# A change to a kernel

A Trainium2 kernel in raw Bass. Each change is traced through the code before it is run; then its result is given, and at the end why.

## The inputs

From the reference program:

~~~python
D_MODEL = 1024
BATCH = 1
SEQ = 512
DEPTH = 1
DEC_BATCH = 8
DEC_SEQ = 16
PAST_LEN = 512
CHUNK = 64
N_HEADS = 8
N_KV_HEADS = 2
HEAD_DIM = 64
GROUP = N_HEADS // N_KV_HEADS
ATT_WIDTH = N_HEADS * HEAD_DIM
KV_WIDTH = N_KV_HEADS * HEAD_DIM
N_IDX_HEADS = 8
IDX_DIM = 64
MAX_TOPK = 256
Q_BLOCK = 128
N_BUCKETS = 32
MAX_DISTANCE = 128
RW_HEADS = 8
RW_HEAD = 64
RW_WIDTH = RW_HEADS * RW_HEAD
DECAY_LORA = 64
AAA_LORA = 64
GATE_LORA = 128
GN_EPS = 64e-5
D_FF = 4 * D_MODEL
NORM_EPS = 1e-6
NEG = -1e30
RW_SPLITS = (RW_WIDTH, RW_WIDTH, RW_WIDTH, DECAY_LORA, AAA_LORA, GATE_LORA)
RW_COLS = sum(RW_SPLITS)
IN_SPLITS = (ATT_WIDTH, KV_WIDTH, KV_WIDTH, N_IDX_HEADS * IDX_DIM, IDX_DIM, N_IDX_HEADS,
             RW_COLS, D_MODEL, D_MODEL)
IN_COLS = sum(IN_SPLITS)
kernel_name = "dsa_rwkv7_gated_streaming_step"
_drawn_inputs = setup_inputs
def setup_inputs(seed: int = 0) -> dict:
    key = jax.random.key(seed)
    keys = iter(jax.random.split(key, 40))
    def nrm(shape, scale):
        return scale * jax.random.normal(next(keys), shape, jnp.float32)
    def unif(shape, lo, hi):
        return jax.random.uniform(next(keys), shape, jnp.float32, lo, hi)
    D = D_MODEL
    return {
        "x_prompt": nrm((BATCH, SEQ, D), 1.0),
        "x_sample": nrm((DEC_BATCH, DEC_SEQ, D), 1.0),
        "cache_k": nrm((DEPTH, DEC_BATCH, PAST_LEN, N_KV_HEADS, HEAD_DIM), 1.0),
        "cache_v": nrm((DEPTH, DEC_BATCH, PAST_LEN, N_KV_HEADS, HEAD_DIM), 1.0),
        "cache_kidx": nrm((DEPTH, DEC_BATCH, PAST_LEN, IDX_DIM), 1.0),
        "state_wkv": nrm((DEPTH, DEC_BATCH, RW_HEADS, RW_HEAD, RW_HEAD), 0.1),
        "state_shift": nrm((DEPTH, DEC_BATCH, 1, RW_COLS), 1.0),
        "rel_bias": nrm((N_BUCKETS, N_HEADS), 0.5),
        "norm1_g": 1.0 + nrm((DEPTH, D), 0.02),
        "w_in": nrm((DEPTH, D, IN_COLS), D ** -0.5),
        "w_att_out": nrm((DEPTH, ATT_WIDTH, D), ATT_WIDTH ** -0.5),
        "mu_shift": unif((DEPTH, RW_COLS), 0.0, 1.0),
        "w0": unif((DEPTH, RW_WIDTH), -6.0, 0.0),
        "w_decay_up": nrm((DEPTH, DECAY_LORA, RW_WIDTH), 0.1),
        "a0": nrm((DEPTH, RW_WIDTH), 0.1),
        "w_a_up": nrm((DEPTH, AAA_LORA, RW_WIDTH), AAA_LORA ** -0.5),
        "w_g_up": nrm((DEPTH, GATE_LORA, RW_WIDTH), GATE_LORA ** -0.5),
        "k_k": 0.85 + nrm((DEPTH, RW_WIDTH), 0.02),
        "k_a": 1.0 + nrm((DEPTH, RW_WIDTH), 0.02),
        "r_k": nrm((DEPTH, RW_HEADS, RW_HEAD), 0.1),
        "lnx_w": 1.0 + nrm((DEPTH, RW_WIDTH), 0.02),
        "lnx_b": nrm((DEPTH, RW_WIDTH), 0.01),
        "w_rw_out": nrm((DEPTH, RW_WIDTH, D), RW_WIDTH ** -0.5),
        "w_out": nrm((DEPTH, D, D), D ** -0.5),
        "norm2_g": 1.0 + nrm((DEPTH, D), 0.02),
        "w_ff1": nrm((DEPTH, D, D_FF), D ** -0.5),
        "w_ff2": nrm((DEPTH, D_FF, D), D_FF ** -0.5),
        "norm_f_g": 1.0 + nrm((D,), 0.02),
    }
def setup_inputs(seed=0):
    import zlib
    import numpy as np
    out = dict(_drawn_inputs(seed))
    spreads = {}
    factors = {'k_k': 8.388,
     'k_a': 2.899,
     'lnx_w': 8.0,
     'lnx_b': 46.39,
     'norm2_g': 3.243,
     'norm_f_g': 9.666,
     'rel_bias': 3.666}
    for name, (base, spread) in spreads.items():
        noise = np.random.default_rng([zlib.crc32(name.encode()), seed]).standard_normal(out[name].shape)
        drawn = base * np.exp(spread * noise) if base else spread * noise
        out[name] = __import__('jax').numpy.asarray(drawn.astype(out[name].dtype))
    for name, factor in factors.items():
        out[name] = (out[name] * factor).astype(out[name].dtype)
    return out
~~~

## The kernel

This version passes the check below. Parts that the changes do not touch are left out, as marked.

~~~python
from contextlib import ExitStack
import numpy as np
import concourse.bass as bass
from concourse import mybir
from concourse.alu_op_type import AluOpType as ALU
F32 = mybir.dt.float32
F32R = mybir.dt.float32r
BF16 = mybir.dt.bfloat16
ACT = mybir.ActivationFunctionType
D, SEQ, NB, DSEQ, PAST = 1024, 512, 8, 16, 512
TS = NB * DSEQ
T = SEQ + TS
# ... lines 13 to 18 stand in the diff
LK = PAST + DSEQ
DFF = 4 * D
TOPK_P, TOPK_S = min(256, SEQ // 4), min(256, LK // 4)
NEG = -1e30
TAKEN = -3e38
EPS, GN_EPS = 1e-6, 64e-5
# ... lines 25 to 50 left out
LINE = 768
MASK_AT = [0, 128, 384, 768, 1280]
# ... lines 53 to 77 left out
def constants():
    i, j = np.arange(P)[:, None], np.arange(P)[None, :]
    c = {}
    c["ident"] = (i == j) * 1.0
# ... lines 82 to 89 left out
CONST_1 = ("ident", "mean_d", "head_sum", "head_mean", "reset")
def e_constants():
    s, t = np.arange(P)[:, None] % HD, np.arange(HD)[None, :]
    out = []
    for block in (HD, DSEQ):
        same = s // block == t // block
# ... lines 96 to 102 left out
E_LT, E_PAIRT, E_MERGE, E_IDENT = 0, 4 * HD, 5 * HD, 10 * HD
# ... lines 104 to 111 left out
def phase(n):
    order = RW_AT[2:] + TILE_Q[1:]
    return divmod(order.index(n), 3) if n in order else (-1, 0)
TILE_AT = [NT - 1] + list(range(NT - 1))
def merges(i):
# ... lines 117 to 122 stand in the diff
    return x.rearrange("p (o c) -> p o c", o=1).to_broadcast([x.shape[0], n, x.shape[1]])
def bias_onehot():
    rel = np.arange(LINE) - LINE_0
    return np.array([[1.0 if bucket(int(r)) == b else 0.0 for r in rel] for b in range(32)])
def spread_masks():
# ... lines 128 to 132 left out
class Lane:
    def __init__(self, eng, own):
        self.eng, self.own, self.counts, self.last = eng, own, {}, None
    def __call__(self, ins, signal=None):
        sem = signal if signal is not None else self.own
        if isinstance(sem, tuple):
            ins.then_inc(sem[0], 1)
            self.last = sem
# ... lines 141 to 144 left out
        self.last = (sem, self.counts[key])
    def settle(self):
        if self.last is not None:
            self.eng.wait_ge(*self.last)
def build(nc, dram):
    base = (nc.sbuf_base + 63) // 64 * 64
    KI = 1024
    def at(name, kib, shape, dt=F32):
        return nc.alloc_sbuf_tensor_at(name, shape, dt, offset=base + int(kib * KI))
# ... lines 154 to 160 left out
    ar = at("ar", 56, [P, 4, NT, 2, P])
# ... lines 162 to 181 left out
    ident, mean_d, head_sum, head_mean = (const1[:, n * P:(n + 1) * P] for n in range(4))
# ... lines 183 to 192 left out
    wi = at("wi", C0 + 12.25, [P, NT, NH])
# ... lines 194 to 200 left out
    W0 = 153
# ... lines 202 to 212 left out
    e1 = at("e1", W0 + 36.75, [P, T])
    sq = at("sq", W0 + 39.25, [P, 2, T])
    rstd = at("rstd", W0 + 44.25, [P, T])
    sq_sum = at("sq_sum", W0 + 31.75, [P, T])
    onehot = at("onehot", W0 + 46.75, [32, LINE])
# ... lines 218 to 225 stand in the diff
    state = at("state", W0 + 30.25, [P, 4, HD])
    s_all = at("s_all", W0 + 31.25, [P, NB, 4, HD])
    from_state, u_eo = at("from_state", W0 + 49, [P, 4, 2, P]), at("u_eo", W0 + 49, [P, 2, NH, HD])
    v_eo = at("v_eo", C0 + 2, [P, 2, 4 * P])
    y_mean, y_tmp = at("y_mean", C0 + 12.25, [P, NT, NH]), at("y_tmp", C0 + 11.25, [P, NH])
    y_var, y_rs = at("y_var", C0 + 10.9375, [P, NT, NH]), at("y_rs", C0 + 11.09375, [P, NT, NH])
# ... lines 232 to 260 left out
    with ExitStack() as ctx:
        def sem(name):
            return ctx.enter_context(nc.semaphore(name))
        acc = ctx.enter_context(nc.psum_tensor("acc", [P, 2, 1024], F32))
        wk = ctx.enter_context(nc.psum_tensor("wk", [P, 4, 512], F32))
        tile_acc = [acc[:, n, A0:A0 + T] for n in range(2)]
        wk_lo = wk[:, 0:2, :].rearrange("p a b -> p (a b)")[:, A0:]
        wk_hi = wk[:, 2:4, :].rearrange("p a b -> p (a b)")[:, A0:]
# ... lines 269 to 295 left out
        inv_t_first, first_turned, inv_first = sem("inv_t_first"), sem("first_turned"), sem("inv_first")
        part_mm, part_set, update_mm, inv_set = sem("part_mm"), sem("part_set"), sem("update_mm"), sem("inv_set")
# ... lines 298 to 324 left out
        def store(eng, dst, src):
            eng.dma_start(dst, src).then_inc(out_done, 16)
            n_out[0] += 1
        block = ctx.enter_context(nc.Block())
        @block.sync
        def _(sp):
            sp.dma_start(const1[:, P:2 * P], dram["const1"][:, P:2 * P]).then_inc(mean_in, 16)
            for dst, name in ((rb, "rel_bias"), (onehot, "onehot")):
                sp.dma_start(dst[:], dram[name]).then_inc(table_in, 16)
            for i in range(4):
                sp.dma_start(xT[:, 2 * i:2 * i + 2, :], dram["xT"][:, 2 * i:2 * i + 2, :]).then_inc(x_in[i], 16)
            sp.dma_start(vec[:], dram["vec"]).then_inc(vec_in, 16)
            for u in range(RAW):
                sp.dma_start(w_raw[:, u, :], dram["w"][u]).then_inc(w_landed[u], 16)
            for dst, src in ((const1[:, 0:P], dram["const1"][:, 0:P]), (const1[:, 2 * P:], dram["const1"][:, 2 * P:]),
                             (shf[:], dram["shift_in"]), (lora[:], dram["lora"]), (gate_up[:], dram["gate_up"]),
                             (wi_mask[:], dram["wi_mask"])):
                sp.dma_start(dst, src).then_inc(const_in, 16)
            def load_units(lo, hi):
                while lo % RAW:
                    sp.wait_ge(w_split, lo - RAW + 1)
                    sp.dma_start(w_raw[:, lo % RAW, :], dram["w"][lo]).then_inc(w_landed[lo % RAW], 16)
                    lo += 1
                with sp.Fori(lo // RAW, hi // RAW) as i:
                    for r in range(RAW):
                        sp.wait_ge(w_split, i * RAW + (r - RAW + 1))
                        sp.dma_start(w_raw[:, r, :], dram["w"][bass.ds(i * RAW + r, 1)].rearrange("u p n -> (u p) n")
                                     ).then_inc(w_landed[r], 16)
                for u in range(hi // RAW * RAW, hi):
                    sp.wait_ge(w_split, u - RAW + 1)
                    sp.dma_start(w_raw[:, u % RAW, :], dram["w"][u]).then_inc(w_landed[u % RAW], 16)
            def load_at(u):
                sp.wait_ge(w_split, u - RAW + 1)
                sp.dma_start(w_raw[:, u % RAW, :], dram["w"][stream_at(u)]).then_inc(w_landed[u % RAW], 16)
            load_units(RAW, U_GATE + 4)
            sp.wait_ge(bonus_set, 4)
            sp.wait_ge(prep_set, 4)
            sp.dma_start(s_all[:].rearrange("p b j d -> p b (j d)"), dram["s_pairs"].rearrange("b p j d -> p b (j d)")
                         ).then_inc(s_landed, 16)
            for n in range(NB // 2):
                sp.wait_ge(s_new_set, n + 1)
# ... lines 366 to 372 stand in the diff
                    sp.wait_ge(fv_mm, NT)
                src = bass.AP(dram["line"].tensor, h * P * LINE + LINE_0 - (SEQ - P), [[LINE - 1, P], [1, SEQ]])
                sp.dma_start(bias_p[:, h, :], src).then_inc(bias_in[h % 4], 16)
            for h in range(NH):
                src = bass.AP(dram["line"].tensor, h * P * LINE + LINE_0 - PAST, [[LINE - 1, DSEQ], [1, LK]])
                sp.dma_start(bias_s[h * DSEQ:(h + 1) * DSEQ, :], src).then_inc(bias_in[4], 16)
            def load_k(b):
                if b >= 2:
                    sp.wait_ge(logit_mm, unit(S_FIRST + b - 2, 2) + 1)
                sp.dma_start(kc[b % 2][:], dram["k_cache"][b]).then_inc(kc_in[b % 2], 16)
            def load_v(b):
                if b >= 2:
                    sp.wait_ge(pv_mm, weighed(S_FIRST + b - 2, True))
                sp.dma_start(vc[b % 2][:], dram["v_cache"][b]).then_inc(vc_in[b % 2], 16)
            sp.wait_ge(s_stored, 16 * NB // 2)
            sp.wait_ge(state_set, 2 * (NT - 1) + 1)
            sp.dma_start(dram["wkv_prompt"], state[:]).then_inc(state_stored, 16)
            for u in range(U_GATE + 4, U_OUT):
                load_at(u)
                d = (u - U_GATE - 5) // 2
                if u == U_GATE + 8:
                    sp.wait_ge(y_mm, NT)
# ... lines 395 to 402 left out
        @block.gpsimd
        def _(pool):
# ... lines 405 to 440 left out
            for i in range(NT):
                pool.wait_ge(pair_set, 4 * i + 2)
                for level in range(merges(i)):
                    n = stage(i, level)
                    if n >= 2:
                        pool.wait_ge(part_mm, 2 * n - 2)
                    m = e_masks[:, E_MERGE + level * HD:E_MERGE + (level + 1) * HD]
                    nc.gpsimd.tensor_tensor(merge[n % 2][:], br[i % 2][:, :, 0, :], over_heads(m, NH), ALU.mult).then_inc(merge_set, 1)
                if i:
                    norm_y(i - 1)
            norm_y(NT - 1)
            def tiles_p(x):
                return x.rearrange("p (n t) -> p n t", n=NT)
# ... lines 454 to 468 left out
        @block.tensor
        def _(pe):
            mm, tr = nc.tensor.matmul, nc.tensor.transpose
            def gemm(u, out, first, last, x_hi, x_lo, k0, slot=None, each=None):
                pe.wait_ge(w_split, u + 1)
                s = u % SPLIT if slot is None else slot
                for b in range(4):
# ... lines 476 to 479 left out
                    for n, (w_, x_) in enumerate(((w_h, x_hi), (w_h, x_lo), (w_l, x_hi))):
                        go, end = first and b == 0 and n == 0, last and b == 3 and n == 2
                        mm(out[:, 0:CUT], w_, x_[:, k0 + b, 0:CUT], start=go, stop=end)
                        done = mm(out[:, CUT:T], w_, x_[:, k0 + b, CUT:T], start=go, stop=end)
                done.then_inc(w_used, 1)
            pe.wait_ge(table_in, 16 * N_TABLE)
            mm(wk_hi[0:NH, 0:CUT], rb[:], onehot[:, 0:CUT], start=True, stop=True)
            mm(wk_hi[0:NH, CUT:LINE], rb[:], onehot[:, CUT:LINE], start=True, stop=True).then_inc(line_mm, 1)
            pe.wait_ge(mean_in, 16)
            for src, sem_, count in ((sq_sum, sum_set, KD - 2), (sq[:, 1, :], sq_ready, KD)):
                pe.wait_ge(sem_, count)
                first = src is sq_sum
                mm(wk_lo[:, 0:CUT], mean_d, src[:, 0:CUT], start=first, stop=not first)
                done = mm(wk_lo[:, CUT:T], mean_d, src[:, CUT:T], start=first, stop=not first)
            done.then_inc(sq_used, 1)
            def score_units(lo, hi):
                for u in range(lo, hi):
# ... lines 497 to 502 left out
                    r = slice(HD * (h % 2), HD * (h % 2) + HD)
                    mm(wk[:, h % 2, 0:P * (q + 1)], qit[r, h // 2, q * P:(q + 1) * P], kit[r, 0:P * (q + 1)],
                       start=True, stop=True).then_inc(sc_mm, 1)
            def sample_steps(lo, hi):
                for b in range(lo, hi):
                    if b < NB:
# ... lines 509 to 514 left out
                        mm(wk_hi[:, 0:CUT], qis[:, b, :], kx[:, b, 0:CUT], start=True, stop=True)
                        mm(wk_hi[:, CUT:PAST], qis[:, b, :], kx[:, b, CUT:], start=True, stop=True)
                        mm(wk_hi[:, PAST:LK], qis[:, b, :], kit[0:HD, SEQ + b * DSEQ:SEQ + (b + 1) * DSEQ],
                           start=True, stop=True).then_inc(ss_mm, 1)
                    if b >= 1:
# ... lines 520 to 523 left out
                        mm(wk_lo[:, 0:CUT], wi_mat[:, c, :], relu_s[:, c % 2, 0:CUT], start=c == 0, stop=c == NB - 1)
                        mm(wk_lo[:, CUT:LK], wi_mat[:, c, :], relu_s[:, c % 2, CUT:LK],
                           start=c == 0, stop=c == NB - 1).then_inc(ss_sum, 1)
            def codes(j):
# ... lines 528 to 534 left out
                js = slice(j * P, (j + 1) * P)
                for cols in (slice(0, CUT), slice(CUT, T)):
                    for half, out in ((slice(0, HD), wk_lo), (slice(HD, P), wk_hi)):
                        done = mm(out[:, cols], lora[half, js], xlora[half, cols], start=True, stop=True)
                done.then_inc(codes_mm, 1)
            def key_squares(j):
                pe.wait_ge(ksq_set, j + 1)
                mm(wk_lo[:, 0:CUT], head_sum[:], e1[:, 0:CUT], start=True, stop=True)
                mm(wk_lo[:, CUT:T], head_sum[:], e1[:, CUT:T], start=True, stop=True).then_inc(ksq_mm, 1)
            def bonus_sums(j):
# ... lines 545 to 550 left out
                mm(wk_hi[:, 0:CUT], head_sum[:], r[:, 0:CUT], start=True, stop=True)
                mm(wk_hi[:, CUT:T], head_sum[:], r[:, CUT:T], start=True, stop=True).then_inc(rkb_mm, 1)
            for n in range(WIN_TILES):
# ... lines 554 to 563 left out
                if n == 1:
# ... lines 565 to 567 left out
                    for t in range(NT):
                        done = tr(wk[:, 0, t * NH:(t + 1) * NH], wit[HD:HD + NH, t * P:(t + 1) * P], ident[HD:HD + NH, HD:HD + NH])
# ... lines 570 to 572 left out
                    key_squares(j - 1)
                if step == 1 and 0 <= j <= 3:
                    codes(j)
            bonus_sums(3)
            def half(n):
                return slice(HD * n, HD * n + HD)
# ... lines 579 to 589 stand in the diff
                        pe.wait_ge(prep_set, 4)
                bank, src = (512, bt) if which == 0 else (0, kt)
                for j in range(4):
                    for n, (c, p) in enumerate(QUADRANTS):
                        done = mm(acc[half(c), p, bank + j * P:bank + (j + 1) * P],
                                  src[half(p), j, t * P + HD * c:t * P + HD * c + HD], ar[half(p), j, t, :, half(c)],
# ... lines 596 to 598 left out
            def pe_turn(i, n):
                t = TILE_AT[i]
                bank = wk[:, 2 + n // 2, :]
                for j in range(4):
                    done = tr(bank[:, j * P:(j + 1) * P], (vt, bt, kt)[n][:, j, t * P:(t + 1) * P], ident)
                done.then_inc(turn_mm, 1)
            def pe_first(i):
# ... lines 606 to 640 stand in the diff
                pe.wait_ge(pair_set, 4 * i + 4)
                if i:
                    pe.wait_ge(y_centred, i)
                    pe.wait_ge(g_set, g_sets(i))
                for a in range(2):
                    for j in range(4):
                        for c, p in QUADRANTS:
                            done = lone(wk[half(c), p, (4 * a + j) * HD:(4 * a + j + 1) * HD], kr[half(c), 4 * p + j, a, :],
                                        vt[half(c), j, t * P + HD * p:t * P + HD * p + HD], a == 0 and j == 0)
                done.then_inc(fv_mm, 1)
            def pe_from_state(i, c, a):
# ... lines 652 to 654 left out
                for j in range(4):
                    for p in range(2):
                        done = lone(wk[half(c), p, (4 * a + j) * HD:(4 * a + j + 1) * HD], ar[half(p), j, t, a, half(c)],
                                    state[half(p), j, :], False)
                if a == 0:
                    done.then_inc(g_mm, 1)
            def pe_u(i, c):
                pe.wait_ge(g_set, g_sets(i) + (c + 1 if i else 1))
# ... lines 663 to 669 stand in the diff
                t = TILE_AT[i]
                lone(wk[:, 3, 0:4 * HD], ident, state[:].rearrange("p j d -> p (j d)"), True)
                for j in range(4):
                    for p in range(2):
                        at_ = t * P + HD * p
                        lone(wk[half(p), 3, j * HD:(j + 1) * HD], kt[half(c), j, at_:at_ + HD], vt[half(c), j, at_:at_ + HD], False)
            def pe_u_to_state(i, c):
                t = TILE_AT[i]
                pe.wait_ge(u_set, g_sets(i) + c + 1)
                for j in range(4):
                    for p in range(2):
                        at_ = t * P + HD * p
                        done = lone(wk[half(p), 3, j * HD:(j + 1) * HD], bt[half(c), j, at_:at_ + HD], u_sb[half(c), 4 * p + j, :],
                                    False)
                done.then_inc(state_mm, 1)
            def pe_outputs(i):
# ... lines 686 to 688 left out
                for j in range(4):
                    for c, p in QUADRANTS:
                        done = lone(wk[half(c), p, (4 + j) * HD:(5 + j) * HD], br[i % 2][half(c), 4 * p + j, 1, :],
                                    u_sb[half(c), 4 * p + j, :], False)
                done.then_inc(y_mm, 1)
            def pe_y_turn(i, out):
                pe.wait_ge(y_normed, i + 1)
                for j in range(4):
                    done = tr(out[:, j * P:(j + 1) * P], ar[:, j, TILE_AT[i], 1, :], ident)
                done.then_inc(yt_mm, 1)
            def pe_samples_state(n):
                pe.wait_ge(s_landed, 16)
                for b in range(4 * n, 4 * n + 4):
                    for j in range(4):
                        for p in range(2):
                            out = wk[half(p), 2 + n, j * P:(j + 1) * P].rearrange("p (a t) -> p a t", a=2)[
                                :, :, b % 4 * DSEQ:(b % 4 + 1) * DSEQ]
                            done = lone(out, s_all[half(p), b, j, :], ar[half(p), j, NT - 1, :, b * DSEQ:(b + 1) * DSEQ],
                                        b % 4 == 0 and j == 0)
                done.then_inc(start_mm, 1)
            def pe_samples_new(n):
                out, rows = wk[:, 3 - n % 2, :], slice(2 * DSEQ * n, 2 * DSEQ * (n + 1))
# ... lines 711 to 716 left out
                for j in range(4):
                    for p in range(2):
                        at_ = SEQ + HD * p
                        mm(out[half(p), j * P:(j + 1) * P], bt[rows, j, at_:at_ + HD], u_eo[rows, :, 4 * p + j, :], start=True, stop=False)
                        done = mm(out[half(p), j * P:(j + 1) * P], kt[rows, j, at_:at_ + HD],
# ... lines 722 to 728 left out
            for level in range(merges(0)):
                for p in range(2):
                    pe_part(0, level, p)
                if level == 0:
                    pe.wait_ge(turn_set, 1)
                    pe_turn(0, 1)
                if level == 1:
                    pe_turn(0, 2)
                if level == 2:
                    pe.wait_ge(turn_set, 2)
                    pe_samples_state(0)
                    pe.wait_ge(turn_set, 3)
# ... lines 741 to 746 stand in the diff
            pe.wait_ge(start_set, 2)
            for a in range(2):
                for j in range(4):
                    for p in range(2):
                        done = lone(wk[:, p, (4 * a + j) * HD:(4 * a + j + 1) * HD], from_state[:, j, a, :], ident[:, half(p)], False)
# ... lines 752 to 760 left out
                pe_part(1, 0, p)
            pe_outputs(0)
            pe_update(1, 0, 0)
            pe.wait_ge(turn_set, 4)
            pe_turn(1, 1)
# ... lines 766 to 771 stand in the diff
                else:
                    pe.wait_ge(s_new_set, 3)
                    pe_turn(1, 2)
                pe_update(1, level, 0)
                if level == 1:
                    pe_samples_new(1)
                pe_update(1, level, 1)
            for i in range(1, NT - 1):
# ... lines 780 to 809 left out
                pe_update(following, 1, 0)
                pe.wait_ge(state_set, 2 * i + 1)
                pe_turn(following, 2)
                pe_update(following, 1, 1)
                pe.wait_ge(turn_set, 3 * following + 2)
# ... lines 815 to 826 stand in the diff
            for n in range(4):
                done = tr(acc[:, 0, n * P:(n + 1) * P], vT[:, n * P:(n + 1) * P], ident)
            done.then_inc(v_mm, 1)
            pe.wait_ge(turn_set, 3 * i + 3)
            pe.wait_ge(yt_set, i - 1)
# ... lines 832 to 837 left out
            pe_y_turn(i - 1, acc[:, 1, 0:512])
# ... lines 839 to 843 left out
            def gate_stat(j):
                src = sgd[:].rearrange("p (n t) -> p n t", n=NT)
                m = gate_up[:, j * P:(j + 1) * P]
                mm(wk_lo[:, 0:CUT], m, src[:, 0:CUT // P, :], start=True, stop=True)
                mm(wk_lo[:, CUT:T], m, src[:, CUT // P:, :], start=True, stop=True).then_inc(gn_gate, 1)
            def logits(d):
# ... lines 850 to 858 left out
                out = [acc[:, 0, g * 512:g * 512 + w] for g in range(2)]
                for g in range(2):
                    mm(out[g], qT[half(g), j, q * P:(q + 1) * P], kT[half(g), 0:w], start=True, stop=False)
                for g in range(2):
                    mm(out[g], ident_b[:], amask[:, MASK_AT[q]:MASK_AT[q] + w], start=False, stop=True).then_inc(logit_mm, 1)
            def turn(d):
                for g in range(2):
# ... lines 866 to 868 left out
                    for k in range(d // 4 + 1):
                        done = tr(wk[:, g, k * P:(k + 1) * P], prob[:, (2 * d + g) % 4, k * P:(k + 1) * P], ident)
                    done.then_inc(turned, 1)
            def weigh(d):
                q, j = divmod(d, 4)
                pe.wait_ge(turned_set, turn_unit(d, 1) + 1)
                if j == 0 and q == 1:
                    pe.wait_ge(yt_set, NT)
# ... lines 877 to 880 left out
                out = wk[:, 2 + q % 2, :]
                for k in range(q + 1):
                    for g in range(2):
                        done = mm(out[half(g), j * P:(j + 1) * P], v_prompt[:, k, half(g)], prob_t[:, g, k * P:(k + 1) * P],
                                  start=k == 0, stop=k == q)
                done.then_inc(pv_mm, 1)
            def sample_logits(d):
                b = d - S_FIRST
                out = acc[:, 0, :]
# ... lines 890 to 893 left out
                m, at_ = rep[:, b * P:(b + 1) * P], MASK_AT[4]
                mm(out[:, 0:PAST], qs[:, b, :], kc[b % 2][:], start=True, stop=False)
                mm(out[:, 0:PAST], m, amask[:, at_:at_ + PAST], start=False, stop=True)
                mm(out[:, PAST:LK], qs[:, b, :], kT[:, SEQ + b * DSEQ:SEQ + (b + 1) * DSEQ], start=True, stop=False)
                mm(out[:, PAST:LK], m, amask[:, at_ + PAST:at_ + LK], start=False, stop=True).then_inc(logit_mm, 1)
            def sample_turn(d):
                pe.wait_ge(prob_set, unit(d, 2) + 1)
                pe.wait_ge(turned_set, turn_unit(d, 2))
                for k in range(4):
                    tr(wk[:, 0, k * P:(k + 1) * P], prob_s[:, k * P:(k + 1) * P], ident)
                tr(wk[0:DSEQ, 1, 0:P], prob_s[:, PAST:LK], ident).then_inc(turned, 1)
            def sample_weigh(d):
# ... lines 906 to 910 left out
                out = wk[:, 3 - d // 4 % 2, :]
                for k in range(4):
                    mm(out[:, 0:P], vc[b % 2][:, k, :], prob_t_s[:, k * P:(k + 1) * P], start=k == 0, stop=False)
                mm(out[:, 0:P], v_new[:, b, :], prob_t_s[0:DSEQ, 4 * P:5 * P], start=False, stop=True).then_inc(pv_mm, 1)
            for d in range(STEPS):
# ... lines 916 to 921 left out
                else:
                    pe.wait_ge(yt_set, NT - 1)
                gemm(U_GATE + 2 * d, tile_acc[1], True, False, h_hi, h_lo, 0)
                if d == 1:
                    pe_y_turn(NT - 1, wk[:, 3, :])
# ... lines 927 to 951 left out
            def x1_stat(norm):
                for src, sem_, count in ((x_sum, sum_set, (KD - 2) * (norm + 1)), (x_sq, sq_ready, KD * (norm + 1))):
                    pe.wait_ge(sem_, count)
                    first = src is x_sum
                    mm(wk_lo[:, 0:CUT], mean_d, src[:, 0:CUT], start=first, stop=not first)
                    done = mm(wk_lo[:, CUT:T], mean_d, src[:, CUT:T], start=first, stop=not first)
# ... lines 958 to 1004 left out
        @block.scalar
        def _(act):
# ... lines 1007 to 1021 left out
            def scores_relu(lo, hi):
                for u in range(lo, hi):
# ... lines 1024 to 1027 left out
                    do(A(relu_p[:, u % 2, 0:P * (q + 1)], wk[:, h % 2, 0:P * (q + 1)], ACT.Relu), sc_relu)
# ... lines 1029 to 1034 left out
            def store_line(piece):
                rows = slice(piece * P // len(LINE_AT), (piece + 1) * P // len(LINE_AT))
# ... lines 1037 to 1039 left out
            for n in range(WIN_TILES):
# ... lines 1041 to 1055 left out
                elif n <= 4:
                    j = n - 1
                    do(A(qit[:, j, :], a[:, 0:SEQ], ACT.Copy, scale=HD ** -0.5))
                    for half in range(2):
                        src = a[HD * half:HD * half + HD, SEQ:T].rearrange("p (b t) -> p b t", b=NB)
                        dst = qis[:].rearrange("p b (h t) -> p b h t", h=NH)[:, :, 2 * j + half, :]
                        do(A(dst, src, ACT.Copy, scale=HD ** -0.5), freed(n) if half else None)
                    if n == 2:
                        act.wait_ge(wi_turned, 1)
                        do(A(wi[:].rearrange("p t h -> p (t h)"), wk[:, 0, 0:NT * NH], ACT.Copy), wi_set)
# ... lines 1066 to 1071 left out
                elif n in RW_AT:
# ... lines 1073 to 1079 left out
                    dst = {12: xlora[:], 13: sgd[:]}.get(c)
                    if dst is None:
                        dst = (rx[:, j % 2, :], kxs[:, j % 2, :], vt[:, j, :])[kind]
# ... lines 1083 to 1085 left out
                    do(A(dst, a, ACT.Copy, scale=omm[:, c:c + 1]), shifted)
                else:
# ... lines 1088 to 1091 left out
                    else:
# ... lines 1093 to 1095 left out
                        for g in range(2):
                            rows = slice(HD * g, HD * g + HD)
                            src = a[rows, SEQ:T].rearrange("p (b t) -> p b t", b=NB)
                            dst = qs[rows, :, :].rearrange("p b (h t) -> p b h t", h=NH)[:, :, 4 * g + j, :]
                            do(A(dst, src, ACT.Copy, scale=-HD ** -0.5), freed(n) if g else None)
# ... lines 1101 to 1112 left out
                if n == MASKS_AT:
                    act.wait_ge(line_out, 16 * len(LINE_AT))
                    act.dma_start(e_masks[:], dram["e_masks"]).then_inc(masks_in, 16)
# ... lines 1116 to 1153 left out
            def columns(x):
                return x.rearrange("p j c -> p (j c)")
            def act_turned(i, n):
                t = TILE_AT[i]
                act.wait_ge(turn_mm, 3 * i + n + 1)
                do(A((vt, bt, kt)[n][:, :, t * P:(t + 1) * P], wk[:, 2 + n // 2, :].rearrange("p (j c) -> p j c", j=4), ACT.Copy), turn_set)
# ... lines 1160 to 1170 stand in the diff
            def act_u(i, rows):
                act.wait_ge(u_mm, g_sets(i) + rows.start // HD + 1)
                do(A(columns(u_sb[rows]), wk[rows, 2, :], ACT.Copy), u_set)
            def act_y_square(i):
                t = TILE_AT[i]
# ... lines 1176 to 1181 left out
            def act_y_turned(i, src):
                act.wait_ge(yt_mm, i + 1)
                do(A(ar[:, :, TILE_AT[i], 0, :], src.rearrange("p (j c) -> p j c", j=4), ACT.Copy), yt_set)
            def half_a(g):
                return slice(HD * g, HD * g + HD)
            lower, upper, every = slice(0, HD), slice(HD, P), slice(0, P)
# ... lines 1188 to 1194 left out
            for n in range(2):
                act.wait_ge(start_mm, n + 1)
                do(A(from_state[:].rearrange("p j a c -> p (j a) c")[:, :, HD * n:HD * n + HD],
                     wk[:, 2 + n, :].rearrange("p (g c) -> p g c", g=8), ACT.Copy), start_set)
            for e in range(2):
                do(A(v_eo[:, e, :].rearrange("p (j c) -> p j c", j=4), vt[:, :, SEQ:T], ACT.Copy,
                     scale=e_masks[:, E_PARITY + e:E_PARITY + e + 1]), v_eo_set)
# ... lines 1202 to 1207 left out
            for e in range(2):
                do(A(columns(u_eo[:, e]), columns(u_sb[:]), ACT.Copy, scale=e_masks[:, E_PARITY + e:E_PARITY + e + 1]), u_eo_set)
            for level in range(1, merges(1)):
                act_part(1, level)
                if level == 1:
                    act_y_square(0)
                if level == 3:
                    act_y_root(0)
            act_turned(1, 2)
            for i in range(1, NT - 1):
# ... lines 1218 to 1228 left out
                act_y_turned(i - 1, wk[:, 2, :])
# ... lines 1230 to 1234 left out
            i = NT - 1
            do(A(ident_b[:], ident, ACT.Copy), rep_set)
# ... lines 1237 to 1240 left out
            do(A(v_new[:].rearrange("p b c -> p (b c)"), acc[0:DSEQ, 1, :], ACT.Copy), v_set)
            do(A(v_prompt[:].rearrange("p b c -> p (b c)"), acc[:, 0, 0:512], ACT.Copy), v_set)
            act_g(i, upper)
            act_y_turned(i - 1, acc[:, 1, 0:512])
            act_u(i, upper)
            act.wait_ge(y_mm, NT)
            def tiles_a(x):
                return x.rearrange("p (n t) -> p n t", n=NT)
# ... lines 1249 to 1266 left out
            def turned_out(d):
# ... lines 1268 to 1270 left out
                for g in range(2):
                    act.wait_ge(turned, turn_unit(d, g) + 1)
                    do(A(prob_t[:, g, 0:w], wk[:, g, 0:w], ACT.Copy), turned_set)
            def sample_turned_out(d):
# ... lines 1275 to 1279 left out
                do(A(prob_t_s[0:DSEQ, 4 * P:5 * P], wk[0:DSEQ, 1, 0:P], ACT.Copy))
                do(A(prob_t_s[:, 0:PAST], wk[:, 0, 0:PAST], ACT.Copy), turned_set)
            def att_of(q):
                act.wait_ge(pv_mm, weighed(4 * q + 3))
                do(A(ar[:, :, q, 1, :], wk[:, 2 + q % 2, :].rearrange("p (j t) -> p j t", j=4), ACT.Copy), att_out)
            def sample_of(d):
                b = d - S_FIRST
                act.wait_ge(pv_mm, weighed(d, True))
                for g in range(2):
                    src = wk[half_a(g), 3 - d // 4 % 2, 4 * g * DSEQ:4 * (g + 1) * DSEQ].rearrange("p (j t) -> p j t", j=4)
                    do(A(ar[half_a(g), :, NT - 1, 1, b * DSEQ:(b + 1) * DSEQ], src, ACT.Copy), sample_out)
# ... lines 1291 to 1297 left out
            act_y_square(NT - 1)
            act.wait_ge(state_stored, 16)
            for d in range(STEPS):
# ... lines 1301 to 1308 left out
                if d == 0:
                    act_y_root(NT - 1)
                if d == 1:
                    act_y_turned(NT - 1, wk[:, 3, :])
                if d in NORM_AT:
# ... lines 1314 to 1317 left out
                    else:
                        act.wait_ge(v_stored, 16)
                        act.wait_ge(yt_set, NT)
# ... lines 1321 to 1389 left out
        @block.vector
        def _(dve):
# ... lines 1392 to 1446 left out
            def topk_rounds(first, count):
                for q, r, k in rounds[first:first + count]:
# ... lines 1449 to 1461 left out
            def shift(n):
                c = RW_ORDER[RW_AT.index(n)]
                kind, j = c // 4, c % 4
                dst = {12: xlora[:], 13: sgd[:]}.get(c)
                if dst is None:
                    dst = (rx[:, j % 2, :], kxs[:, j % 2, :], vt[:, j, :])[kind]
                a, m = tile_acc[n % 2], v("mu", c)
                d_s = dst[:, SEQ:T].rearrange("p (b t) -> p b t", b=NB)
# ... lines 1470 to 1473 left out
                do(V.scalar_tensor_tensor(dst[:, 1:SEQ], a[:, 0:SEQ - 1], m, dst[:, 1:SEQ], ALU.mult, ALU.add), freed(n))
            def tiles(x):
                return x.rearrange("p (n t) -> p n t", n=NT)
            def half_d(g):
                return slice(HD * g, HD * g + HD)
# ... lines 1479 to 1533 left out
                return x[:, t, :].rearrange("q (j p) -> q j p", j=4)
            def dve_pairs(i, n, p):
                mask = e_masks[:, E_LT + P * (i == 0):E_LT + P * (i == 0) + P]
                dst, bank = (kr, 0) if n else (br[i % 2], 512)
                dve.wait_ge(pair_mm[p], 2 * i + n + 1)
                do(V.tensor_tensor(dst[:, 4 * p:4 * p + 4].rearrange("p j a c -> p j (a c)"),
# ... lines 1540 to 1556 stand in the diff
                dve.wait_ge(state_mm, n + 1)
                do(V.tensor_tensor(state[:], wk[:, 3, 0:4 * HD].rearrange("p (j d) -> p j d", j=4),
                                   pc[:, :, n:n + 1].to_broadcast([P, 4, HD]), ALU.mult), state_set)
            def dve_y_centre(i):
                t = TILE_AT[i]
                y, mean = wk[:, 0:2, 256:512].rearrange("q p (j d) -> q j p d", j=4), head_stat(y_mean, t)
# ... lines 1563 to 1584 left out
            def dve_sample_states(n):
                new = s_all[:, 2 * n:2 * n + 2]
                dve.wait_ge(s_new_mm, n + 1)
                do(V.tensor_tensor(new, wk[:, 3 - n % 2, :].rearrange("p (j e d) -> p e j d", j=4, e=2), new, ALU.add))
                do.settle()
                decay = pc[:, :, 8 + 2 * n:10 + 2 * n].rearrange("p j (e o) -> p e j o", o=1).to_broadcast([P, 2, 4, HD])
                do(V.tensor_tensor(new, new, decay, ALU.mult), s_new_set)
            dve.wait_ge(masks_in, 16)
            do.settle()
            do(V.memset(state[:], 0.0), state_set)
            for p in range(2):
                dve_pairs(0, 0, p)
# ... lines 1597 to 1603 stand in the diff
                dve_pairs(1, 0, p)
                dve_first(1, p)
            dve.wait_ge(fv_mm, 1)
            for p in range(2):
                dve_pairs(1, 1, p)
# ... lines 1609 to 1625 left out
            for i in range(1, NT - 1):
# ... lines 1627 to 1649 left out
            i = NT - 1
# ... lines 1651 to 1653 left out
            def reduced(d, i, src, bias, w):
# ... lines 1655 to 1660 left out
                do(V.tensor_tensor_reduce(logit[:, i % 2, 0:w], src, bias, 1.0, 3e38, ALU.add, ALU.min, least[:, n:n + 1]), logit_set)
# ... lines 1662 to 1668 left out
            for d in range(STEPS):
                q, j = divmod(d, 4)
                w = MASK_W[q]
                for g in range(2):
# ... lines 1673 to 1675 left out
                    reduced(d, g, acc[:, 0, g * 512:g * 512 + w], bias_p[:, h, SEQ - P - q * P:SEQ - P - q * P + w], w)
                if d == 0:
                    dve_y_var(NT - 1)
                early = TOPK_IN_STEP[d] // 2
                topk_rounds(done_rounds, early)
                if d == 0:
                    dve_y_root(NT - 1)
                for g in range(2):
                    normalized(d, g, prob[:, (2 * d + g) % 4, 0:w])
                if d >= S_FIRST:
                    if d == S_FIRST:
                        dve.wait_ge(bias_in[4], 16 * NH)
                    reduced(d, 2, acc[:, 0, 0:LK], bias_s[:], LK)
# ... lines 1689 to 1769 left out
def lay_out(i):
# ... lines 1771 to 1778 left out
    at = np.cumsum([0, 512, 128, 128, 512, 64, 8, 1792, D, D])
# ... lines 1780 to 1787 left out
    for c in range(KD):
        cs = slice(c * P, (c + 1) * P)
        stream += [units(ga[:, cs]), units(gb[:, cs]), units(w_att[:, cs]), units(w_rw[:, cs])]
    stream += [units(i["w_out"][0][:, c * P:(c + 1) * P]) for c in range(KD)]
    for half in range(2):
# ... lines 1793 to 1806 left out
    one = {
# ... lines 1808 to 1819 left out
        "e_masks": e_constants().astype(f),
# ... lines 1821 to 1826 left out
def hand_back(r):
    y = np.asarray(r["y"]).transpose(2, 1, 0).reshape(T, D)
    k, vv, ki = (np.asarray(r[n]).T for n in ("new_k", "new_v", "new_kidx"))
    last = np.asarray(r["last_row"]).transpose(2, 1, 0).reshape(NB + 1, 14 * P)
# ... lines 1831 to 1833 left out
    return tuple(np.ascontiguousarray(a) for a in (
        y[:SEQ].reshape(1, SEQ, D), y[SEQ:].reshape(NB, DSEQ, D),
        k[:SEQ].reshape(kv), vv[:SEQ].reshape(kv), ki[:SEQ].reshape(1, 1, SEQ, HD), wp, last[0].reshape(1, 1, 1, -1),
        k[SEQ:].reshape(kvs), vv[SEQ:].reshape(kvs), ki[SEQ:].reshape(1, NB, DSEQ, HD), ws, last[1:].reshape(1, NB, 1, -1)))
def kernel(**inputs):
# ... lines 1839 to 1842 left out
    dram = {n: nc.dram_tensor(n, a.shape, F32, kind="ExternalInput").ap() for n, a in arrays.items()}
    dram |= {n: nc.dram_tensor(n, s, F32, kind="ExternalOutput").ap() for n, s in OUTS.items()}
    dram["line"] = nc.dram_tensor("line_scratch", (NH, P, LINE), F32, kind="Internal").ap()
    dram["wi_by_head"] = nc.dram_tensor("wi_scratch", (NH, TS), F32, kind="Internal").ap()
    build(nc, dram)
    return hand_back(run_bass_kernel_spmd(nc, [arrays], core_ids=[0]).results[0])
~~~

## The check

Each version is built for the chip and then run in the instruction-level simulator with its race detector on. The run must end, and the outputs must be finite and agree with the reference within bounds. A version can fail by a data race, a semaphore race, a deadlock, NaN or inf, wrong values, a read of memory that it has not written, or a refusal by the build. The simulator fills memory that was never written with NaN and refuses most reads of bytes that still belong to an earlier tile.

## Change 1, to the kernel above

~~~diff
--- before.py
+++ after.py
@@ -13,6 +13,7 @@
 P = 128
 KD = D // P
 HD = 64
+HB = 32
 NH = 8
 RW_TILES = 14
 NT = T // P
@@ -117,6 +118,10 @@
     return 5 if i else 3
 def stage(i, level):
     return (5 * i - 2 if i else 0) + level
+def added(i, level):
+    return stage(i, level) + (1 if i else 0)
+def inverted(i):
+    return 2 * added(i, 5 if i else 4)
 def g_sets(i):
     return 2 * i - 1 if i else 0
 def over_heads(x, n):
@@ -218,8 +223,9 @@
     line = at("line", W0 + 49.75, [NH, LINE])
     e_masks = at("e_masks", W0 + 46, [P, E_COLS])
     br = [at(f"br{q}", W0 + (18.25, 0)[q], [P, NH, 2, HD]) for q in range(2)]
-    invs = [at(f"invs{q}", W0 + (22.25, 4)[q], [P, 2, 2, 4, HD]) for q in range(2)]
-    part = at("part", W0 + 8, [P, NH, HD])
+    invs = [at(f"invs{q}", W0 + (22.25, 4)[q], [P, 2, 2, 4, HB]) for q in range(2)]
+    solve = [at(f"solve{q}", W0 + (24.25, 6)[q], [P, 2, 4, HD]) for q in range(2)]
+    part = at("part", W0 + 8, [P, NH, HB])
     merge = [at(f"merge{n}", W0 + 10 + 2 * n, [P, NH, HD]) for n in range(2)]
     kr = at("kr", W0 + 14, [P, NH, 2, HD])
     g_sb, u_sb = at("g_sb", W0 + 26.25, [P, NH, HD]), at("u_sb", W0 + 28.25, [P, NH, HD])
@@ -366,7 +372,7 @@
                 sp.dma_start(dram["wkv_sample"][2 * n:2 * n + 2].rearrange("b p j d -> p b (j d)"),
                              s_all[:, 2 * n:2 * n + 2].rearrange("p b j d -> p b (j d)")).then_inc(s_stored, 16)
             sp.wait_ge(line_out, 16 * len(LINE_AT))
-            sp.wait_ge(inv_set, 2 * stage(NT - 1, merges(NT - 1)))
+            sp.wait_ge(inv_set, inverted(NT - 1))
             sp.wait_ge(y_mm, NT - 1)
             for h in (0, 4, 1, 5, 2, 6, 3, 7):
                 if h == NH - 1:
@@ -579,11 +585,13 @@
             def lone(out, lhsT, rhs, start):
                 return mm(out, lhsT, rhs, start=start, stop=True, skip_group_check=True)
             QUADRANTS = ((0, 0), (1, 1), (0, 1), (1, 0))
+            def block(b):
+                return slice(HB * b, HB * b + HB)
             def pe_pairs(i, which):
                 t = TILE_AT[i]
                 if which == 0:
                     if i:
-                        pe.wait_ge(inv_set, 2 * stage(i - 1, merges(i - 1)))
+                        pe.wait_ge(inv_set, inverted(i - 1))
                     else:
                         pe.wait_ge(*freed(WIN_TILES - 2))
                         pe.wait_ge(*freed(WIN_TILES - 1))
@@ -606,35 +614,52 @@
                 for p in range(2):
                     pe.wait_ge(inv_t_first, 2 * i + p + 1)
                     for j in range(4):
-                        for c in range(2):
-                            done = mm(acc[half(c), p, 512 + j * HD:512 + (j + 1) * HD], invs[i % 2][half(c), p, 1, j, :],
-                                      ident[half(c), half(c)], start=True, stop=True)
+                        for b in range(4):
+                            mm(acc[block(b), p, 512 + j * HB:512 + (j + 1) * HB], solve[i % 2][block(b), p, j, block(b % 2)],
+                               ident[block(b), block(b)], start=True, stop=True)
+                    for b in range(4):
+                        done = mm(acc[block(b), p, 640:768].rearrange("q (j d) -> q j d", j=4), ident[block(b), block(b)],
+                                  solve[i % 2][block(b), p, :, block(b % 2)], start=True, stop=True)
                     done.then_inc(first_turned, 1)
             def pe_part(i, level, p):
                 n = stage(i, level)
                 if level:
-                    pe.wait_ge(inv_set, 2 * (n - 1) + p + 1)
+                    pe.wait_ge(inv_set, 2 * added(i, level - 1) + p + 1)
                 else:
                     pe.wait_ge(inv_first, 2 * i + p + 1)
                     pe.wait_ge(pair_set, 4 * i + 3 + p)
                 pe.wait_ge(merge_set, n + 1)
                 for j in range(4):
-                    for c in range(2):
-                        done = mm(acc[half(c), p, j * HD:(j + 1) * HD], merge[n % 2][half(c), 4 * p + j, :],
-                                  invs[i % 2][half(c), p, 0, j, :], start=True, stop=True)
+                    for b in (range(4) if level < 4 else (0, 2)):
+                        to, cols = (b, b % 2) if level < 4 else (b + 1, 1)
+                        done = mm(acc[block(to), p, j * HB:(j + 1) * HB], merge[n % 2][block(b), 4 * p + j, block(cols)],
+                                  invs[i % 2][block(b), p, 0, j, :], start=True, stop=True)
                 done.then_inc(part_mm, 1)
             def pe_update(i, level, p):
-                n, last = stage(i, level), level == merges(i) - 1
-                pe.wait_ge(part_set, 2 * n + p + 1)
+                pe.wait_ge(part_set, 2 * stage(i, level) + p + 1)
                 inv, inv_t = invs[i % 2][:, p, 0], invs[i % 2][:, p, 1]
-                for j in range(4):
-                    for c in range(2):
-                        if not last:
-                            mm(acc[half(c), p, 512 + j * HD:512 + (j + 1) * HD], inv_t[half(c), j, :], part[half(c), 4 * p + j, :],
-                               start=True, stop=True)
-                        done = mm(acc[half(c), p, 768 + j * HD:768 + (j + 1) * HD], part[half(c), 4 * p + j, :],
-                                  inv_t[half(c), j, :], start=True, stop=True)
+                if level == 4:
+                    for j in range(4):
+                        for b in (1, 3):
+                            at_ = 512 + j * HD + HB
+                            done = mm(acc[block(b - 1), p, at_:at_ + HB], part[block(b), 4 * p + j, :], inv_t[block(b), j, :],
+                                      start=True, stop=True)
+                else:
+                    for j in range(4):
+                        for b in range(4):
+                            if i or level < 2:
+                                mm(acc[block(b), p, 512 + j * HB:512 + (j + 1) * HB], inv_t[block(b), j, :],
+                                   part[block(b), 4 * p + j, :], start=True, stop=True)
+                            done = mm(acc[block(b), p, 640 + j * HB:640 + (j + 1) * HB], part[block(b), 4 * p + j, :],
+                                      inv_t[block(b), j, :], start=True, stop=True)
                 done.then_inc(update_mm, 1)
+            def pe_diagonal(i, p):
+                pe.wait_ge(inv_set, 2 * added(i, 3 if i else 2) + p + 1)
+                for b in range(4):
+                    out = acc[block(b), p, 512:768].rearrange("q (j d) -> q j d", j=4)[:, :, block(b % 2)]
+                    done = mm(out, ident[block(b), block(b)], invs[i % 2][block(b), p, 1, :, :], start=True, stop=True)
+                if not i:
+                    done.then_inc(update_mm, 1)
             def pe_from_v(i):
                 t = TILE_AT[i]
                 pe.wait_ge(turn_set, 3 * i + 1)
@@ -663,7 +688,7 @@
                 for p in range(2):
                     for j in range(4):
                         n = 4 * p + j
-                        done = mm(wk[half(c), 2, n * HD:(n + 1) * HD], invs[i % 2][half(c), p, 1, j, :], g_sb[half(c), n, :],
+                        done = mm(wk[half(c), 2, n * HD:(n + 1) * HD], solve[i % 2][half(c), p, j, :], g_sb[half(c), n, :],
                                   start=True, stop=True)
                 return done
             def pe_to_state(i, c):
@@ -741,6 +766,8 @@
                     pe_samples_state(1)
                 for p in range(2):
                     pe_update(0, level, p)
+            for p in range(2):
+                pe_diagonal(0, p)
             pe_from_v(0)
             pe_pairs(1, 0)
             pe.wait_ge(fv_mm, 1)
@@ -766,6 +793,8 @@
             pe_update(1, 0, 1)
             for level in range(1, merges(1)):
                 for p in range(2):
+                    if level == 4:
+                        pe_diagonal(1, p)
                     pe_part(1, level, p)
                 if level < 4:
                     pe_samples_new((0, 0, 2, 3)[level])
@@ -815,12 +844,14 @@
                 pe_y_turn(i - 1, wk[:, 2, :])
                 for level in range(2, merges(following)):
                     for p in range(2):
+                        if level == 4:
+                            pe_diagonal(following, p)
                         pe_part(following, level, p)
                     for p in range(2):
                         pe_update(following, level, p)
             i = NT - 1
             pe_from_v(i)
-            pe.wait_ge(inv_set, 2 * stage(i, merges(i)))
+            pe.wait_ge(inv_set, inverted(i))
             pe_from_state(i, 0, 0)
             for b in range(NB):
                 tr(acc[0:DSEQ, 1, b * P:(b + 1) * P], vT[:, SEQ + b * DSEQ:SEQ + (b + 1) * DSEQ], ident)
@@ -1160,11 +1191,11 @@
             def act_first(i):
                 for p in range(2):
                     act.wait_ge(first_turned, 2 * i + p + 1)
-                    do(A(columns(invs[i % 2][:, p, 0]), acc[:, p, 512:768], ACT.Copy), inv_first)
+                    do(A(invs[i % 2][:, p].rearrange("q n j d -> q (n j d)"), acc[:, p, 512:768], ACT.Copy), inv_first)
             def act_part(i, level):
                 for p in range(2):
                     act.wait_ge(part_mm, 2 * stage(i, level) + p + 1)
-                    do(A(columns(part[:, 4 * p:4 * p + 4, :]), acc[:, p, 0:256], ACT.Copy), part_set)
+                    do(A(columns(part[:, 4 * p:4 * p + 4, :]), acc[:, p, 0:4 * HB], ACT.Copy), part_set)
             def act_g(i, rows):
                 act.wait_ge(g_mm, g_sets(i) + rows.start // HD + 1)
                 do(A(g_sb[rows].rearrange("q (p j) d -> q p (j d)", p=2), wk[rows, 0:2, 0:256], ACT.Copy), g_set)
@@ -1540,17 +1571,22 @@
                                    acc[:, p, bank:bank + 512].rearrange("p (j c) -> p j c", j=4), over_heads(mask, 4), ALU.mult),
                    pair_set)
             def dve_first(i, p):
-                first = invs[i % 2][:, p, 1]
+                first = solve[i % 2][:, p]
                 do(V.tensor_tensor(first, acc[:, p, 512:1024].rearrange("q (j a d) -> q j a d", j=4, a=2)[:, :, 0, :],
                                    over_heads(e_masks[:, E_PAIRT:E_PAIRT + HD], 4), ALU.mult))
                 do.settle()
                 do(V.tensor_tensor(first, first, over_heads(e_masks[:, E_IDENT:E_IDENT + HD], 4), ALU.add), inv_t_first)
             def dve_inverse(i, level, p):
-                dve.wait_ge(update_mm, 2 * stage(i, level) + p + 1)
-                if level == merges(i) - 1:
-                    dst, src = invs[i % 2][:, p, 1].rearrange("q j d -> q (j d)"), acc[:, p, 768:1024]
+                dve.wait_ge(update_mm, 2 * added(i, level) + p + 1)
+                if level == (4 if i else 3):
+                    mask = e_masks[:, E_LT + P * (i == 0) + HD:E_LT + P * (i == 0) + P]
+                    do(V.tensor_tensor(solve[i % 2][:, p], acc[:, p, 512:768].rearrange("q (j d) -> q j d", j=4), over_heads(mask, 4),
+                                       ALU.mult), inv_set)
+                    return
+                if level == 2 and not i:
+                    dst, src = invs[i % 2][:, p, 1].rearrange("q j d -> q (j d)"), acc[:, p, 640:768]
                 else:
-                    dst, src = invs[i % 2][:, p].rearrange("q n j d -> q (n j d)"), acc[:, p, 512:1024]
+                    dst, src = invs[i % 2][:, p].rearrange("q n j d -> q (n j d)"), acc[:, p, 512:768]
                 do(V.tensor_tensor(dst, dst, src, ALU.add), inv_set)
             def dve_state(i, c):
                 n = 2 * TILE_AT[i] + c
@@ -1597,7 +1633,7 @@
                 dve_first(0, p)
             for p in range(2):
                 dve_pairs(0, 1, p)
-            for level in range(merges(0)):
+            for level in range(merges(0) + 1):
                 for p in range(2):
                     dve_inverse(0, level, p)
             for p in range(2):
~~~

### Trace

1. Hunks in order.
- `HB = 32`; `added(i, level)` and `inverted(i)` recount `update_mm` and `inv_set`.
- `invs` shrinks to [P,2,2,4,32], `solve` [P,2,4,64] is new, `part` shrinks to [P,8,32].
- `inv_set` waits on SP, in `pe_pairs` and before the last `pe_from_state` use `inverted`.
- `pe_first`, `pe_part`, `pe_update` use 32-partition `block(b)` matmuls into `acc`; `pe_diagonal` is new.
- `pe_u` reads `solve`; `pe_diagonal` is called for tile 0, tile 1 and `following`.
- `act_first` copies both inverses; `act_part` copies 128 columns.
- `dve_first` writes `solve`; `dve_inverse` gains a masked last level; tile 0 runs one more level.

2. Space. `invs0` at W0+22.25: 2·2·4·32·4 = 2048 bytes, ending at 24.25. `solve0` at 24.25: 2·4·64·4 = 2048 bytes, ending at 26.25, where `g_sb` starts. `invs1` covers 4 to 6, `solve1` 6 to 8, `part` 8 to 9. Both pairs fill the old 4 KiB of `invs`; nothing overlaps.

3. The name `block`. `block = ctx.enter_context(nc.Block())` lives in `build`; `def block(b)` is local to the tensor function. `@block.scalar` and `@block.vector` are evaluated in `build` and still see the Block. In the printed lines every use of `block(` inside the tensor function follows its `def`. No clash.

4. Counts. Tile 0: `update_mm` rises twice for each of levels 0, 1, 2 (6) and twice in `pe_diagonal(0, p)` (8). `dve_inverse(0, 3, p)` waits for 2·3+p+1 = 7, 8. `inverted(0)` = 2·added(0,4) = 8. Tile 1: stage(1,0) = 3, added = 4, first wait 9, which follows 8. Level 4: added = 8, waits 17, 18; `inverted(1)` = 2·9 = 18. Tile 2 starts at added(2,0) = 9, wait 19. Last tile, i = 4: stage(4,5) = 23, added 24, `inverted` = 48 = 8 + 4·10. `part_mm`, `part_set`, `merge_set` keep `stage`, and no extra part is issued. `pe_part(1,1,p)` waits `inv_set` 2·4+p+1 = 9, 10, the increments of `dve_inverse(1,0,p)`. The counts agree.

5. Does `pe_diagonal` overwrite columns 512:768 while VectorE reads them? It waits `inv_set` 2·added(i,3)+p+1; for i = 1 that is 15, 16, the increment of `dve_inverse(1,3,p)`, the last reader of that bank for that p. For i = 0 it is 5, 6, from `dve_inverse(0,2,p)`. Closed by that wait, which also covers its read of `invs[.., 1]`.

6. Who writes before the first read? `dve_first` writes all of `solve[i%2][:, p]` and signals `inv_t_first`, which `pe_first` waits on. `pe_first` fills 512:640 (four j, four b) and 640:768; `act_first` copies 256 columns into the 256 elements of `invs[:, p]`. `dve_inverse(0,2,p)` reads only 640:768, the half still written at that level. At level 4 the diagonal writes column block b%2 of block b; the update writes blocks 0 and 2 at 512+64j+32. Blocks 1 and 3, columns 0:32 of each j, stay stale: columns 512:544, 576:608 from level 3 and 640:672, 704:736 likewise, finite values. For tile 0 the unwritten off-diagonal blocks hold level 1 and level 2 results, also written. The mask is meant to zero them; its construction is in lines left out. `act_part` at level 4 copies stale but written rows of blocks 0 and 2, which the update does not read.

7. Written-bits. Every new matmul has `start=True, stop=True`, so each overwrites its own elements and clears only bits; the diagonal data survive the later level 4 update. Nothing accumulates in these banks.

8. `solve` reuse. `dve_inverse` overwrites `solve` after `update_mm`, which follows `pe_first` in TensorE order; matmuls complete in program order by the Trainium skill, "PSUM — Partial Sum Buffer". `pe_u(i, c)` formerly read `invs[.., 1]` finished by the last `inv_set` of the tile; for tile 0 that moment moves from count 6 to count 8. Is `pe_u(0, ·)` behind count 8? `pe_pairs(1, 0)` waits `inverted(0)` = 8 and stands before the tile 0 state steps. Closed for tile 0. For the last tile the printed `inverted(i)` wait closes it. For middle tiles the call order lies in lines left out; the count was the same event before the change.

9. Row tiles in one bank. The Trainium skill, "PSUM — Partial Sum Buffer", says different column tiles may share a bank at once, different row tiles may not, and the measured collision is two row tiles writing one bank × quadrant. The new loops, levels 0 to 3: b = 0..3 uses row tile 32b and writes quadrant b, so each quadrant of a bank is written from one row tile only. No shared quadrant there.

10. Level 4 breaks that pairing. `pe_part(i,4,p)` reads rows of block 0 and writes block 1, rows of block 2 into block 3, in columns 0:128 of `acc[:, p]`. The previous writer of those quadrants was `pe_part(i,3,p)` from rows 1 and 3; between them stand `part_mm`, `part_set`, `update_mm`, `inv_set` 15/16, which `pe_part` waits on. Ordered.

11. The second bank at level 4. `pe_diagonal(1,p)` writes quadrant 0 of bank 512:1024 from row tile 0 and quadrant 2 from row tile 2, without an increment when i > 0. `pe_update(1,4,p)` writes quadrant 0 from row tile 1 and quadrant 2 from row tile 3. Is there a completion between them? The order is diagonal(p), part(p), then update(p). `pe_part(1,4,p)` increments `part_mm` on a later matmul, ScalarE waits for it, and `pe_update` waits `part_set` 2·7+p+1 = 15, 16. Since matmuls finish in program order, the diagonal is complete by then. This explains the placement of `pe_diagonal` before `pe_part`, and the suspicion closes on the `part_set` wait.

12. After level 4. The next writer of that bank, `pe_pairs(i+1, 0)`, waits `inverted(i)`. For tile 0 `pe_from_v(0)` writes `wk`, not `acc`. `pe_first` to `pe_update(i,0,p)`: `act_first` signals `inv_first`, waited on in `pe_part` level 0. ScalarE in `act_part` reads bank 0:512 while VectorE reads 512:1024: different banks.

13. Legality. Operands start at partitions 0, 32, 64, 96 and outputs likewise; the Trainium skill, "TensorE: Matmul & The Clock Gate", allows tile positions 0/32/64/96 and reports a measured 4×4 packing. `lhsT` and `rhs` share their block in every new matmul. Outputs with shape [32,4,32] stay within one bank. The masked VectorE product has one PSUM input.

14. Values. Level 4: part = merge[block 0, cols 32:64]ᵀ · inv₀, on block 1; update = partᵀ · inv_t₁ on block 0, upper columns. The old term part·inv_t over 64 rows reduces to this block when the level 4 mask selects only the cross-32 pairs. Columns HD:P of the `E_LT` mask pair with the a = 1 half in `dve_pairs`; that it includes the diagonal rests on lines left out.

15. Weighing. No count, space or first-read fault follows from the printed lines. The riskiest new access is the level 4 update into quadrants the diagonal wrote from another row tile, closed by `pe.wait_ge(part_set, 2 * stage(i, level) + p + 1)`. Remaining doubt lies in the unprinted mask and in 32-row tiles sharing a bank. The forecast is a pass.

Verdict before the run: it passes the check (chance of passing: 77 in 100).

### Result

The version passed the check. It also gave the right result on a Trainium2 chip.

## Why change 1 passed

A near version failed with a data race:

~~~text
PsumBankConflict: PSUM bank conflict (core 0): PE WRITE(acc) and the earlier PE WRITE(acc) both use PSUM bank 1, partitions 0-31, and nothing orders them: the earlier instruction is PE instruction #2344 and engine PE is only synchronized with PE instructions through #2335. PSUM collision: two Tensor Engine matmuls from different row tiles (stationary operands at SBUF partitions 0 and 32, tiling mode 32x32) write the same PSUM bank quadrant (partitions 0-31 and 0-31) without ordering. The PE array runs different row tiles of one tiling mode concurrently; on trn2 this is NRT error 1004 (PSUM_COLLISION) at 4 or more fp32 columns per matmul and silently wrong sums at 1-2 columns.
[cut]
~~~

From that version to this one:

~~~diff
--- before.py
+++ after.py
@@ -655,6 +655,5 @@
                 done.then_inc(update_mm, 1)
             def pe_diagonal(i, p):
-                if not i:
-                    pe.wait_ge(inv_set, 2 * added(0, 2) + p + 1)
+                pe.wait_ge(inv_set, 2 * added(i, 3 if i else 2) + p + 1)
                 for b in range(4):
                     out = acc[block(b), p, 512:768].rearrange("q (j d) -> q j d", j=4)[:, :, block(b % 2)]
@@ -795,8 +794,7 @@
             for level in range(1, merges(1)):
                 for p in range(2):
+                    if level == 4:
+                        pe_diagonal(1, p)
                     pe_part(1, level, p)
-                if level == 4:
-                    for p in range(2):
-                        pe_diagonal(1, p)
                 if level < 4:
                     pe_samples_new((0, 0, 2, 3)[level])
@@ -847,8 +845,7 @@
                 for level in range(2, merges(following)):
                     for p in range(2):
+                        if level == 4:
+                            pe_diagonal(following, p)
                         pe_part(following, level, p)
-                    if level == 4:
-                        for p in range(2):
-                            pe_diagonal(following, p)
                     for p in range(2):
                         pe_update(following, level, p)
~~~

The weak place is the bank of `acc` that holds columns 512:1024 of `acc[:, p]`, bank 1 for p = 0, at level 4. `pe_diagonal` writes partitions 0-31 there with its stationary operand at partition 0. `pe_update` then writes the same quadrant with `part[block(b), ...]`, b = 1, from partition 32. The Trainium skill, "PSUM — Partial Sum Buffer", says that two row tiles must not write one bank × quadrant without synchronisation, and the message states the same rule.

In this version `pe_diagonal(i, p)` stands before `pe_part(i, 4, p)`. That function's last matmul increments `part_mm`, `act_part` waits on it and signals `part_set`, and `pe_update` opens with `pe.wait_ge(part_set, 2 * stage(i, level) + p + 1)`, 15 and 16 for tile 1. Matmuls end in program order, so the diagonal is complete before the update starts.

In the near version the diagonal came after both parts. `part_set` then covered TensorE only up to the parts, and the diagonal carries no increment when i > 0. The message fits: bank 1 (p = 0), partitions 0-31, operands at partitions 0 and 32, #2344 lying past the synchronised #2335. The message names neither function, but in the printed lines only the level 4 update with b = 1 writes that quadrant from a 32-row tile at partition 32, and between `pe_part(i, 4, 0)` and that update only the b = 0 diagonal matmul writes it from partition 0. The distance agrees if only matmuls are numbered: eight of `pe_part(i, 4, 1)` and then that diagonal make nine, from #2335 to #2344.

The added `inv_set` wait keeps the moved diagonal behind `dve_inverse(i, 3, p)`; the move without it is not run.

The trace in hindsight. Step 11 decided it: it found the diagonal and the level 4 update sharing a quadrant from different row tiles, and closed that on `part_set` 15, 16, the ordering the near version lacked. Step 5 closed the companion `inv_set` wait. 

Steps 6 and 14 rested on left-out lines for the `E_LT` mask, step 8 on left-out call order for the middle tiles, and step 12 took the order from `pe_update` to the next `pe_pairs` without seeing all calls. The pass settles the mask's zeros and diagonal and those orders for the simulator; the correct chip run supports 32-row tiles writing separate quadrants of one bank.

To carry over. When a change makes matmuls whose output quadrant differs from their operands' start partition, list for each PSUM bank × quadrant the row tiles that write it in turn. Between two different row tiles of one tiling mode find an explicit drain of TensorE, or a semaphore wait on TensorE whose increment comes from a matmul issued at or after the earlier write, or from another engine that has waited on such a matmul, as `part_set` does here.
